# A change to a kernel

A Trainium2 kernel in raw Bass. Each change is traced through the code before it is run; then its result is given, and at the end why.

## The inputs

From the reference program:

~~~python
D_MODEL = 1024
BATCH = 1
SEQ = 256
DEPTH = 2
CHUNK = 64
Q_BLOCK = 128
HEAD_DIM = 64
EPS = 1e-6
ROPE_THETA = 500000.0
ROPE_DIMS = HEAD_DIM // 4
A_HEADS = 4
A_VDIM = 2 * HEAD_DIM
B_HEADS = 8
B_LEFT_CHUNKS = 8
B_BAND = (B_LEFT_CHUNKS + 1) * CHUNK
REL_CLIP = 128
C_HEADS = 8
BRANCH_WIDTH = 512
N_BRANCH = 3
PEER_HEADS = 8
N_KEYS = 128
N_EXPERTS = N_KEYS * N_KEYS
PEER_QDIM = 256
PEER_HALF = PEER_QDIM // 2
PEER_TOPK = 16
PEER_TOKEN_BLOCK = 128
A_QK_W = A_HEADS * 2 * HEAD_DIM
A_V_W = A_HEADS * A_VDIM
B_W = B_HEADS * HEAD_DIM
C_W = C_HEADS * HEAD_DIM
GATE_W = N_BRANCH * D_MODEL
SPLIT_SIZES = (A_QK_W, A_QK_W, A_V_W, B_W, B_W, B_W, C_W, C_W, C_W, GATE_W)
SPLIT_POINTS = tuple(int(v) for v in np.cumsum(SPLIT_SIZES)[:-1])
IN_COLS = sum(SPLIT_SIZES)
kernel_name = 'hybrid_diff_band_stickbreak_peer'
_drawn_inputs = setup_inputs
def setup_inputs(seed: int = 0) -> dict:
    key = jax.random.key(seed)
    ks = jax.random.split(key, 20)
    nrm = lambda k, shape, sc: jax.random.normal(k, shape, jnp.float32) * sc
    gain = lambda k, shape: 1.0 + 0.02 * jax.random.normal(k, shape, jnp.float32)
    return {
        'x': nrm(ks[0], (BATCH, SEQ, D_MODEL), 1.0),
        'norm1_g': gain(ks[1], (DEPTH, D_MODEL)),
        'w_in': nrm(ks[2], (DEPTH, D_MODEL, IN_COLS), D_MODEL ** -0.5),
        'a_qnorm_g': gain(ks[3], (DEPTH, HEAD_DIM)),
        'a_knorm_g': gain(ks[4], (DEPTH, HEAD_DIM)),
        'lam_q1': nrm(ks[5], (DEPTH, HEAD_DIM), 0.1),
        'lam_k1': nrm(ks[6], (DEPTH, HEAD_DIM), 0.1),
        'lam_q2': nrm(ks[7], (DEPTH, HEAD_DIM), 0.1),
        'lam_k2': nrm(ks[8], (DEPTH, HEAD_DIM), 0.1),
        'a_subln_g': gain(ks[9], (DEPTH, A_VDIM)),
        'b_qnorm_g': gain(ks[10], (DEPTH, HEAD_DIM)),
        'b_knorm_g': gain(ks[11], (DEPTH, HEAD_DIM)),
        'b_rel_bias': nrm(ks[12], (DEPTH, B_HEADS, 2 * REL_CLIP + 1), 0.1),
        'w_branch': nrm(ks[13], (DEPTH, N_BRANCH, BRANCH_WIDTH, D_MODEL), BRANCH_WIDTH ** -0.5),
        'w_out': nrm(ks[14], (DEPTH, D_MODEL, D_MODEL), D_MODEL ** -0.5),
        'norm2_g': gain(ks[15], (DEPTH, D_MODEL)),
        'peer_wq': nrm(ks[16], (DEPTH, D_MODEL, PEER_HEADS * PEER_QDIM), D_MODEL ** -0.5),
        'peer_subkeys': nrm(ks[17], (DEPTH, 2, PEER_HEADS, N_KEYS, PEER_HALF), PEER_HALF ** -0.5),
        'peer_u': nrm(ks[18], (DEPTH, N_EXPERTS, D_MODEL), D_MODEL ** -0.5),
        'peer_v': nrm(ks[19], (DEPTH, N_EXPERTS, D_MODEL), PEER_HEADS ** -0.5),
    }
def setup_inputs(seed=0):
    import zlib
    import numpy as np
    out = dict(_drawn_inputs(seed))
    spreads = {}
    factors = {'b_qnorm_g': 4.161, 'b_knorm_g': 4.197}
    for name, (base, spread) in spreads.items():
        noise = np.random.default_rng([zlib.crc32(name.encode()), seed]).standard_normal(out[name].shape)
        drawn = base * np.exp(spread * noise) if base else spread * noise
        out[name] = __import__('jax').numpy.asarray(drawn.astype(out[name].dtype))
    for name, factor in factors.items():
        out[name] = (out[name] * factor).astype(out[name].dtype)
    return out
~~~

## The kernel

This version passes the check below. Parts that the changes do not touch are left out, as marked.

~~~python
import math
from contextlib import ExitStack
import numpy as np
import concourse.bass as bass
from concourse import mybir
D, T, LAYERS = 1024, 256, 2
P = 128
TT = T // P
KC = D // P
HD = 64
A_HEADS, B_HEADS, C_HEADS = 4, 8, 8
PEER_HEADS, KEYS, TOPK = 8, 128, 16
REL = 128
SLOTS, SLOT = 4, 1024
# ... lines 15 to 21 stand in the diff
N_U = N_EARLY + 2 * FILL
N_POOL = N_U + SLOTS
N_DVE = N_LAYER - N_POOL
SPARSE = 32
DENSE = T - SPARSE
PARTS = P // SPARSE
GROUPS = DENSE // 4
RING = 4 * SPARSE // 32 - 1
GATHERS = 2 * SPARSE
FILL_DOTS = (10, 19, 28, FILL - 3, FILL - 2, FILL - 1)
STEPS = list(FILL_DOTS)
STEPS += [FILL + 2 + i for i in range(SPARSE - len(STEPS))]
FIRST_SUM = STEPS[-1] + 2 - FILL
STEPS += [FILL + FIRST_SUM + i for i in range(SPARSE)]
LAST_SUM = STEPS[-1] - FILL
EXTRA = GROUPS - FILL + 3
DOUBLED = [(u * EXTRA) // (FILL - 6) for u in range(FILL)]
def groups_of(pair):
    extra = min(DOUBLED[pair], EXTRA)
    two = pair and extra > min(DOUBLED[pair - 1], EXTRA)
    last = pair + extra
    return [(e, n) for e, n in (((0, last - 1), (1, last)) if two else ((1, last),)) if n < GROUPS]
PAIR_OF = {n: pair for pair in range(FILL) for _, n in groups_of(pair)}
BUILT = [4 * sum(1 for n in PAIR_OF if PAIR_OF[n] <= pair) for pair in range(FILL)]
ROUNDS = N_LAYER // SLOTS
N_USED = 27 + 18 + 6 + 6
UP_ORDER = (2, 0, 1)
BLOCKS = (6, 7, 0, 1, 3, 4, 8, 2, 5)
STEP_SLOTS = (2, 1) * 8
STEP_FROM = [sum(STEP_SLOTS[:i]) for i in range(17)]
EPS = 1e-6
SCALE = HD ** -0.5
NEG = -1e30
C_N1, C_N2, C_SUB, C_LAMI, C_OML, C_COS, C_SIN = 0, 8, 16, 17, 18, 19, 35
C_GAIN, C_LAM = 51, 307
C_HEAD = 563
N_PAR = 567
TOK, VV, QKT, GATE, YT, MRG, BIAS, SCR = 0, 6144, 9216, 15360, 21504, 24576, 26624, 28672
ROPE, LAMW, PAR, MASKS = MRG, MRG + 256, SCR + 3072, SCR + 3072 + 608
SRING, PTR, YSQ, YAN, UPT = 0, 1536, 2560, 3584, 4608
PQT, SSB, CAND, EQ, TOPV, TOPI, TOPF, BV, BEST_D = (
    0, 4096, 9216, 11264, 13312, 13824, 14336, 14848, 16384)
class Signal:
    def __init__(self, sem, per_layer, start=0):
        self.sem, self.per_layer, self.start = sem, per_layer, start
    def at(self, layer, n):
        return layer * self.per_layer + (self.start + n)
# ... lines 69 to 71 left out
    def one(self, ins):
        self.n += 1
# ... lines 74 to 77 left out
def build(nc, x_in, stream, w_u, w_v, subk, params, bias_in, u_rows, gain_rows, out):
# ... lines 79 to 86 left out
    with ctx:
# ... lines 88 to 110 left out
        hT_hi, hT_lo = hT[:, :, 0, :], hT[:, :, 1, :]
        hot = overlay(("hot_0", [P, 4, 3, KEYS], FR), ("hot_1", [P, 4, 3, KEYS], FR))
        (wgt,) = overlay(("wgt", [P, 2, 2, 2, DENSE], FR))
        diag, rstd_b, gsum, ginv = overlay(("diag", [P, TT, P], F), ("rstd_b", [P, T], F), ("gsum", [P, 8], F), ("ginv", [P, 8], F))
        sb("hot_or_wgt", [P, 2 * 4 * 3 * KEYS])
        x = sb("x", [P, TT, D])
        route_hi = sb("route_hi", [P, T], FR)
        route = sb("route", [P, 2, T])
        low = sb("low", [P, 4, KEYS])
        _, m_hi, m_lo = overlay(("at_tok", [P, TOK + 8], F), ("m_hi", [P, KC, T], FR), ("m_lo", [P, KC, T], FR))
        _, y_c, y_b, y_a = overlay(("at_qkt", [P, QKT], F), ("y_c", [P, 2, 4, T], FR), ("y_b", [P, 2, 4, T], FR),
                                   ("y_a", [P, 2, 4, T], FR))
        y_parts = (y_a, y_b, y_c)
        _, keep_hi, keep_lo = overlay(("at_gate", [P, GATE], F), ("keep_hi", [P, 6, 512], FR), ("keep_lo", [P, 6, 512], FR))
        _, sums_r = overlay(("at_mrg", [P, MRG + 512], F), ("sums_r", [P, 2, P], FR))
        arena = sb("arena", [P, KEYS * T])
        ps = ctx.enter_context(nc.psum_tensor("ps", [P, 8, 512], F))
        def view(off, *shape):
            n = int(np.prod(shape))
            v = arena[:, off:off + n]
            names = "abcd"[:len(shape)]
            if len(shape) == 1:
                return v
            spec = f"p ({' '.join(names)}) -> p {' '.join(names)}"
            return v.rearrange(spec, **dict(zip(names, shape)))
        tok = view(TOK, 6, TT, 512)
        vals = view(VV, 3, TT, 512)
        qkT = view(QKT, 6, 4, T)
        gates = view(GATE, 3, TT, D)
        yT = view(YT, 3, 4, T)
        merged = view(MRG, TT, D)
        bias = view(BIAS, B_HEADS, T)
        subT = view(BIAS, 16, P)
        sq = view(QKT, 8, 512)
        nsq = view(SCR, TT, D)
        cz = view(SCR, 6, 512)
        ce = view(YT, 6, 512)
        sring = view(SRING, 3, 2, 256)
        ptr = view(PTR, 2, 512)
        ysq = view(YSQ, 2, 512)
        yan = view(YAN, 2, 512)
        upt = view(UPT, 2, 512)
        pqT = view(PQT, 16, T)
        q_rest = view(CAND, 4, T)
        scores = view(SSB, TT, 16, P)
        cand = view(CAND, 8, 16, 16)
# ... lines 157 to 163 stand in the diff
        pab = pabf.bitcast(U32)
        firsts = ps[:, 1, 384:512].rearrange("p (a b) -> p a b", a=8)
        chosen = ps[:, 4:8, :].rearrange("p n (h k a) -> p (n h) k a", h=2, k=16)
        bd = view(BEST_D, TT, 128)
        rt_tok = view(0, TT, 3, P)
        keys_ps = ps[:, 6, 0:KEYS]
        def route_ps(t):
            return ps[:, (7, 5)[t], :]
        route_lo = ps[:, 6, KEYS:KEYS + T]
        g_parts = [ps[:, 4 * k:4 * k + 2, :].rearrange("p a (t s j) -> p (a t) s j", t=2, s=2) for k in range(2)]
        G = view(0, KEYS, DENSE)
# ... lines 175 to 181 stand in the diff
        scale_of = ya_rs[:, 0, 0:1]
        outT = view(8 * DENSE, 8, T)
        htmp = view(GATE, 4, 512)
        par = view(PAR, N_PAR)
        strict, from_here, ones = (view(MASKS + P * k, P) for k in range(3))
        rope_t = view(ROPE, 2, 8, 16)
        lam_w = view(LAMW, 2, HD)
        nmax, rsum, rinv = (view(MRG + 384 + 32 * k, 16, 2) for k in range(3))
        gains_loaded = sem("gains_loaded")
        w_loaded = [Signal(sem(f"w_loaded{s}"), ROUNDS * 16) for s in range(SLOTS)]
        hi_ready = Signal(sem("hi_ready"), N_LAYER, SLOTS)
        w_ready = Signal(sem("w_ready"), N_DVE, SLOTS)
        early_ready = Signal(sem("early_ready"), N_POOL)
        early_mm = Signal(sem("early_mm"), EARLY)
        early_gelu = Signal(sem("early_gelu"), EARLY, 2)
        fill_mm = Signal(sem("fill_mm"), 2 * FILL)
        fill_gelu = Signal(sem("fill_gelu"), FILL)
        fill_used = Signal(sem("fill_used"), FILL, 2)
        kept_done = Signal(sem("kept_done"), GROUPS, 4)
        w_used = Signal(sem("w_used"), N_USED)
        masks_ready = Signal(sem("masks_ready"), 1)
        y_split = Signal(sem("y_split"), 3)
        par_loaded = Signal(sem("par_loaded"), 16)
        bias_loaded = Signal(sem("bias_loaded"), 16)
        subk_loaded = Signal(sem("subk_loaded"), 16)
        constants = sem("constants")
        x_ready = [Signal(sem(f"x_ready{n}"), 16) for n in range(4)]
        v_part = Signal(sem("v_part"), 3)
        v_lows = Signal(sem("v_lows"), 4)
        outT_ready = Signal(sem("outT_ready"), 4)
        outT_mm = Signal(sem("outT_mm"), 4)
        xs_loaded = Signal(sem("xs_loaded"), 16 * PARTS)
        gain_loaded = Signal(sem("gain_loaded"), 16)
        rows_known = Signal(sem("rows_known"), 1)
        gathered = [Signal(sem(f"gathered{b}"), 16 * len(range(b, GATHERS, RING))) for b in range(RING)]
        g_taken = Signal(sem("g_taken"), GATHERS)
        hid_gelu = Signal(sem("hid_gelu"), 1)
        wgt_hi = Signal(sem("wgt_hi"), PAIRS)
        sums_moved = Signal(sem("sums_moved"), PARTS - 1)
        diag_ready = Signal(sem("diag_ready"), 1)
        spread_mm = Signal(sem("spread_mm"), 1)
        spread_ready = Signal(sem("spread_ready"), 1)
        renormed = Signal(sem("renormed"), 4)
        squared = Signal(sem("squared"), 4)
        rstd_ready = Signal(sem("rstd_ready"), 4)
# ... lines 227 to 235 left out
        gate_ev = [Signal(sem(f"gate_ev{t}"), 6) for t in range(TT)]
# ... lines 237 to 282 left out
        rt_ready = Signal(sem("rt_ready"), 2)
# ... lines 284 to 292 left out
        dve_chain, act_chain, pool_chain = sem("dve_chain"), sem("act_chain"), sem("pool_chain")
# ... lines 294 to 383 left out
        def _(pool):
# ... lines 385 to 401 left out
            with pool.Fori(0, LAYERS) as layer:
# ... lines 403 to 412 left out
                for t in range(TT):
# ... lines 414 to 423 left out
                nc.gpsimd.tensor_tensor(bias[:], bias[:],
                                        blockmask[:].unsqueeze(1).broadcast_to([P, B_HEADS, 2 * P]),
# ... lines 426 to 428 left out
                for t in range(TT):
                    inverse_root(ya_rs[:, t, :], ya_ss[:, t, :], P, ya_ssr, t + 1, ya_rsr)
                for t in range(TT):
                    inverse_root(rstd[:, t:t + 1], ssq[:, t:t + 1], D, squared, TT + t + 1, rstd_ready)
# ... lines 433 to 437 left out
                def gather(q):
                    table, s = (u_rows, q) if q < SPARSE else (w_v.rearrange("l p k n -> (l p k) n"), q - SPARSE)
# ... lines 440 to 476 left out
        def _(pe):
# ... lines 478 to 509 left out
            for layer in range(LAYERS):
# ... lines 511 to 515 left out
                def by_token(lhs, bank, n0, signal, first_wait, lhs_wait=lambda k, t: None, after=lambda k: None):
                    for k in range(4):
                        pe.wait_ge(w_ready.sem, w_ready.at(layer, n0 + k + 1))
                        for t in range(TT):
# ... lines 520 to 543 left out
                def c_transposes(ten):
                    for t in range(TT):
                        pe.wait_ge(qkv_ev.sem, qkv_ev.at(layer, 2 * (ten - 4) + t + 1))
                        side_tile(2 * (ten - 4) + t, ten, t)
                def ab_transposes(ten):
                    for t in range(TT):
# ... lines 550 to 624 left out
                def gate_slot(n):
# ... lines 626 to 630 left out
                    for t in range(TT):
# ... lines 632 to 682 left out
                for t in range(TT):
# ... lines 684 to 691 left out
                for u in range(12):
# ... lines 693 to 697 left out
                    for t in range(TT):
# ... lines 699 to 757 left out
                def route_transposes(t):
                    pe.wait_ge(rt_ready.sem, rt_ready.at(layer, t + 1))
                    transposes(route_ps(t), rt_tok[:, t, :, :].rearrange("p a b -> p (a b)"), 3
                               ).then_inc(rtT_mm.sem, 1)
                def early_slot(q, k, e, n):
                    pe.wait_ge(early_ready.sem, early_ready.at(layer, n + (e + 1)))
                    for kc in range(KC):
                        last = product(ps[:, 2 + k, e * DENSE:(e + 1) * DENSE],
                                       [w[:, 2 * k + e, kc * P:(kc + 1) * P] for w in (w_hi, w_lo)],
                                       [h[:, kc, SPARSE:T] for h in (hT_hi, hT_lo)],
# ... lines 768 to 770 left out
                with pe.Fori(0, EARLY // 2 - 1) as r:
# ... lines 772 to 775 left out
                for k in range(2):
                    pe.wait_ge(early_gelu.sem, early_gelu.at(layer, EARLY - 3 + k))
                    for e in range(2):
                        early_slot(EARLY - 2 + k, k, e, N_EARLY - SLOTS + 2 * k)
# ... lines 780 to 788 left out
                def fill_slot(u, k, e):
                    pe.wait_ge(early_ready.sem, early_ready.at(layer, u * 2 + (N_EARLY + e + 1)))
                    for kc in range(KC):
                        last = product(ps[:, 2 + k, e * DENSE:(e + 1) * DENSE],
                                       [w[:, 2 * k + e, kc * P:(kc + 1) * P] for w in (w_hi, w_lo)],
                                       [h[:, kc, SPARSE:T] for h in (hT_hi, hT_lo)],
# ... lines 795 to 803 left out
                pe.wait_ge(early_gelu.sem, early_gelu.at(layer, EARLY - 1))
# ... lines 805 to 807 left out
                pe.wait_ge(early_gelu.sem, early_gelu.at(layer, EARLY))
# ... lines 809 to 862 left out
        def _(act):
# ... lines 864 to 869 left out
            for layer in range(LAYERS):
# ... lines 871 to 879 left out
                def split(n, layer=layer):
# ... lines 881 to 887 left out
                    f(w_hi[:, n % SLOTS, :], raw[:, n % SLOTS, :], ACT.Copy).then_inc(hi_ready.sem, 1)
                def square_sums(done):
                    for t in range(TT):
# ... lines 891 to 893 left out
                def round_h(n):
                    f(h_tile(hT_hi, n), htmp[:, n, :].rearrange("p (a b) -> p a b", a=4), ACT.Copy
# ... lines 896 to 900 left out
                def take_spread():
                    act.wait_ge(spread_mm.sem, spread_mm.at(layer, 1))
                    f(rstd_b[:], ps[:, 0, 0:T], ACT.Copy).then_inc(spread_ready.sem, 1)
# ... lines 904 to 923 left out
                def take_block(cb):
                    block = BLOCKS[cb]
                    for t in range(TT):
# ... lines 927 to 933 left out
                        f(where[block][:, t, :], ps[:, bank, :], ACT.Copy, scale=rstd[:, t:t + 1]).then_inc(qkv_ev.sem, 1)
                def take_side_tile(n, ten, t):
# ... lines 936 to 938 left out
                    f(qkT[:, ten, :, t * P:(t + 1) * P], ps[:, bank, :].rearrange("p (a b) -> p a b", a=4),
                      ACT.Copy, scale=gain).then_inc(side_ev.sem, 1)
                def take_c_transposes(ten):
                    for t in range(TT):
                        take_side_tile(2 * (ten - 4) + t, ten, t)
                def take_ab_transposes(ten):
                    for t in range(TT):
# ... lines 946 to 954 left out
                def take_c_scores(c):
# ... lines 956 to 958 left out
                    f(cz[:, c, :], ps[:, 4 + c % 4, :], ACT.Copy, scale=SCALE).then_inc(side_ev.sem, 1)
# ... lines 960 to 969 left out
                def round_keep(i):
                    if i == 0:
                        act.wait_ge(masks_ready.sem, masks_ready.at(layer, 1))
                        f(sums_r[:], view(MASKS + P, 2, P), ACT.Copy)
                    act.wait_ge(keep_ready.sem, keep_ready.at(layer, i + 1))
                    f(keep_hi[:, 3 * i:3 * i + 3, :], ce[:, 3 * i:3 * i + 3, :], ACT.Copy).then_inc(keep_rounded.sem, 1)
# ... lines 976 to 978 left out
                def take_c_out(o):
                    act.wait_ge(cout_mm.sem, cout_mm.at(layer, o + 1))
                    f(yT[:, 2, 2 * o:2 * o + 2, :], ps[:, 6 + o, :].rearrange("p (a b) -> p a b", a=2),
                      ACT.Copy).then_inc(yc_ready.sem, 1)
# ... lines 983 to 1001 left out
                def take_gate(cb):
                    if cb is not None:
                        act.wait_ge(gate_mm.sem, gate_mm.at(layer, 2 * cb + 2))
                        f(gate_tile(cb, 1), ps[:, 7, :], ACT.Copy, scale=rstd[:, 1:2]).then_inc(gate_ev[1].sem, 1)
# ... lines 1006 to 1010 left out
                def take_probT(i):
# ... lines 1012 to 1016 left out
                    f(ptr[:, i % 2, 0:n], ps[:, 4 + i % 2, 0:n], ACT.Copy).then_inc(probT_ready.sem, 1)
                def take_yb(t):
                    act.wait_ge(mix_mm.sem, mix_mm.at(layer, 12 + 4 * t))
                    f(yT[:, 1, :, t * P:(t + 1) * P], ps[:, t, :].rearrange("p (a b) -> p a b", a=4), ACT.Copy
# ... lines 1021 to 1041 left out
                for t in range(TT):
# ... lines 1043 to 1052 left out
                for j in range(PARTS):
                    act.dma_start(xs[j * SPARSE:(j + 1) * SPARSE, :], x[0:SPARSE, 0, :]).then_inc(xs_loaded.sem, 16)
# ... lines 1055 to 1057 left out
                def split_e(slot, rnd, sig, count):
                    act.wait_ge(sig.sem, sig.at(layer, count))
                    act.wait_ge(w_loaded[slot].sem, w_loaded[slot].at(layer, rnd * 16 + 16))
                    f(w_hi[:, slot, :], raw[:, slot, :], ACT.Copy).then_inc(hi_ready.sem, 1)
                for n in range(N_WQ):
                    act.wait_ge(pq_mm.sem, pq_mm.at(layer, n + 1))
                    f(q_rest[:, n % 4, :], ps[:, 4 + n % 4, T:2 * T], ACT.Copy).then_inc(pq_rest.sem, 1)
                    if n + SLOTS < N_WQ:
                        split(N_STREAM - N_WQ + n + SLOTS)
                    elif n < N_WQ - 2:
                        split_e(n + SLOTS - N_WQ, N_STREAM // SLOTS, *used(N_STREAM - N_WQ + n))
                    if n == 6:
                        take_spread()
                for n in range(8):
                    act.wait_ge(s_mm.sem, s_mm.at(layer, n + 1))
                    if n == 0:
                        act.wait_ge(rstd_ready.sem, rstd_ready.at(layer, 4))
                    f(scores[:, n // 4, (n % 4) * 4:(n % 4) * 4 + 4, :],
                      ps[:, n, :].rearrange("p (a b) -> p a b", a=4), ACT.Copy, scale=rstd[:, n // 4:n // 4 + 1]
                      ).then_inc(s_ready.sem, 1)
                    if n < 4:
                        act.wait_ge(renormed.sem, renormed.at(layer, n + 1))
                        round_h(n)
                def early_pair(q, k, rnd, first=False, between=()):
                    for e in range(2):
                        sig, count = used(N_STREAM - 2 + e) if first else (early_mm, q)
                        split_e(2 * (1 - k) + e, rnd, sig, count)
                    for t in between:
                        exponents(t)
                    act.wait_ge(early_mm.sem, early_mm.at(layer, q + 1))
                    at = KEYS - N_EARLY
                    f(G[:, at:at + 2, :] if first else G[:, bass.ds(q * 2 + at, 2), :],
                      ps[:, 2 + k, 0:2 * DENSE].rearrange("p (a b) -> p a b", a=2), ACT.Gelu).then_inc(early_gelu.sem, 1)
                def early_pairs(q0, count):
                    with act.Fori(0, count // 2) as r:
                        for k in range(2):
                            early_pair(r * 2 + (q0 + k), 1 - k, r + (N_STREAM // SLOTS + (q0 + k + 1) // 2))
                def exponents(t):
                    act.wait_ge(best_ready.sem, best_ready.at(layer, t + 1))
                    f(bd[:, t, :], bd[:, t, :], ACT.Exp).then_inc(best_exp.sem, 1)
                early_pair(0, 0, N_STREAM // SLOTS, first=True)
                early_pairs(1, EARLY - 4)
                early_pair(EARLY - 3, 1, N_STREAM // SLOTS + (EARLY - 2) // 2, between=range(TT))
                early_pair(EARLY - 2, 0, N_STREAM // SLOTS + (EARLY - 1) // 2)
                def fill_split(n, sig, count):
                    split_e(n % SLOTS, (N_STREAM + N_EARLY + n) // SLOTS, sig, count)
                for e in range(2):
                    fill_split(e, early_mm, EARLY - 1)
                def take_route(t):
                    act.wait_ge(rtT_mm.sem, rtT_mm.at(layer, t + 1))
                    dense = slice(SPARSE if t == 0 else 0, P)
# ... lines 1109 to 1114 stand in the diff
                f(G[:, KEYS - 2:KEYS, :], ps[:, 3, 0:2 * DENSE].rearrange("p (a b) -> p a b", a=2), ACT.Gelu
# ... lines 1116 to 1121 stand in the diff
                        row = hot[n % 2][:, q, 1, :]
                        last = f(row, row.bitcast(F), ACT.Copy, scale=route_hi[:, SPARSE + 4 * n + q:SPARSE + 4 * n + q + 1].bitcast(F))
                    last.then_inc(hot_weighted.sem, 1)
                act.wait_ge(route_ready.sem, route_ready.at(layer, TT))
                act.sem_inc(seen_act, 1)
                for n in range(2):
                    weigh_hot(n)
                def copy_low(n):
                    act.wait_ge(g_mm.sem, g_mm.at(layer, n + 1))
                    if n:
                        act.wait_ge(g_ready.sem, g_ready.at(layer, n))
                    f(low[:], g_parts[n % 2][:, :, 1, :], ACT.Copy).then_inc(low_copied.sem, 1)
                def take_hidden(u):
                    act.wait_ge(fill_mm.sem, fill_mm.at(layer, 2 * u + 2))
                    built = BUILT[u]
                    hidden_ = ps[:, 2 + u % 2, 0:2 * DENSE].rearrange("p (a b) -> p a b", a=2)
                    last = f(hidden_[:, :, 0:built], hidden_[:, :, 0:built], ACT.Gelu)
                    if built < DENSE:
                        last = f(G[:, fill_key(u):fill_key(u) + 2, built:DENSE], hidden_[:, :, built:DENSE], ACT.Gelu)
                    last.then_inc(fill_gelu.sem, 1)
                for u in range(FILL):
                    for e in range(2):
                        if e == 1:
                            take_hidden(u)
                        for at, n in groups_of(u):
                            if at == e:
                                copy_low(n)
                                if 2 <= n + 1 < GROUPS:
                                    weigh_hot(n + 1)
                        if u == FILL - 3 and e == 1:
                            act.wait_ge(kept_done.sem, kept_done.at(layer, GROUPS))
                            act.sem_inc(seen_act, 1)
                            for k in range(2):
                                at = KEYS - N_EARLY + 2 * k
                                f(wgt[:, k, :, 0, :], G[:, at:at + 2, :], ACT.Copy).then_inc(wgt_hi.sem, 1)
                        fill_split(2 * u + e + 4, fill_mm, 2 * u + e + 1)
                def round_weights(it, k, at):
                    act.wait_ge(v_mm.sem, v_mm.at(layer, it * 2 + (k - 1)))
                    act.sem_inc(seen_act, 1)
                    f(wgt[:, k, :, 0, :], G[:, bass.ds(it * 4 + at, 2), :], ACT.Copy).then_inc(wgt_hi.sem, 1)
                    for e in range(2):
                        split_e(2 * k + e, it + (N_STREAM + N_U) // SLOTS, v_mm, it * 2 + (k - 1))
                with act.Fori(1, EARLY // 2) as it:
                    for k in range(2):
                        round_weights(it, k, KEYS - N_EARLY + 2 * k)
                for p in range(EARLY, FIRST_SUM // 2 * 2):
                    round_weights(p // 2, p % 2, 2 * (p % 2) - 2 * EARLY)
                act.wait_ge(g_taken.sem, g_taken.at(layer, SPARSE))
                act.sem_inc(seen_act, 1)
                f(hid, hid, ACT.Gelu, scale=scale_of).then_inc(hid_gelu.sem, 1)
                def gather_sums(j):
                    f(ring[j - 1][0:SPARSE, :], xs[j * SPARSE:(j + 1) * SPARSE, :], ACT.Copy).then_inc(sums_moved.sem, 1)
                with act.Fori(FIRST_SUM // 2, LAST_SUM // 2) as it:
                    for k in range(2):
                        round_weights(it, k, 2 * k - 2 * EARLY)
                for p in range(LAST_SUM // 2 * 2, PAIRS):
                    round_weights(p // 2, p % 2, 2 * (p % 2) - 2 * EARLY)
# ... lines 1179 to 1183 left out
                for n in range(4):
# ... lines 1185 to 1187 left out
                    f(v_low[:, 2 * n:2 * n + 2, :], ps[:, 2 * n:2 * n + 2, DENSE:2 * DENSE], ACT.Copy
# ... lines 1189 to 1195 left out
        def _(dve):
# ... lines 1197 to 1203 left out
            for layer in range(LAYERS):
# ... lines 1205 to 1209 left out
                def gain_tiles(which, tiles, layer=layer):
                    for n in tiles:
# ... lines 1212 to 1214 left out
                        v.tensor_tensor(htmp[:, n, :].rearrange("p (a b) -> p a b", a=4),
                                        ps[:, n, :].rearrange("p (a b) -> p a b", a=4),
                                        gain.unsqueeze(2).broadcast_to([P, 4, P]), ALU.mult).then_inc(gained.sem, 1)
# ... lines 1218 to 1226 left out
                def scale_tiles():
                    dve.wait_ge(spread_ready.sem, spread_ready.at(layer, 1))
                    dve.sem_inc(seen_dve, 1)
                    for n in range(4):
                        t = n % 2
                        tile = htmp[:, n, :].rearrange("p (a b) -> p a b", a=4)
                        v.tensor_tensor(tile, tile, rstd_b[:, t * P:(t + 1) * P].unsqueeze(1).broadcast_to([P, 4, P]),
# ... lines 1234 to 1263 left out
                def head_norm(i):
# ... lines 1265 to 1268 left out
                    last = v.tensor_tensor(z, z, qk_rs[:, i, :].unsqueeze(2).broadcast_to([P, 8, HD]), ALU.mult)
                    if ten < 2:
# ... lines 1271 to 1273 left out
                        own.one(v.tensor_tensor(z[:, :, 0:16], z[:, :, 0:16],
                                                gain.unsqueeze(1).broadcast_to([P, 8, 16]), ALU.mult).then_inc(dve_chain, 1))
# ... lines 1276 to 1280 left out
                        for j, col in enumerate((C_COS, C_SIN)):
                            tab = par[:, col + 8 * t:col + 8 * t + 8]
                            own.one(v.tensor_tensor(rope_t[:, j, :, :].rearrange("p h (a d) -> p h a d", a=2), pair,
                                                      tab.unsqueeze(1).unsqueeze(1).broadcast_to([P, 8, 2, 8]),
# ... lines 1285 to 1299 left out
                def c_keep(i):
                    dve.wait_ge(dve_chain, c_summed[i])
                    if i == 0:
                        dve.wait_ge(masks_ready.sem, masks_ready.at(layer, 1))
                        blocks = ce[:, 0:2, :].rearrange("p a (h q) -> p (a h) q", q=P)
                        v.tensor_tensor(blocks, blocks, strict.unsqueeze(1).broadcast_to([P, 8, P]), ALU.mult)
# ... lines 1306 to 1308 left out
                    v.tensor_tensor(blocks, blocks, strict.unsqueeze(1).broadcast_to([P, blocks.shape[1], P]), ALU.mult
# ... lines 1310 to 1318 left out
                def c_mask(c):
# ... lines 1320 to 1322 left out
                    v.scalar_tensor_tensor(out=blocks, in0=blocks, scalar=1.0,
                                           in1=strict.unsqueeze(1).broadcast_to([P, 512 // n, P]),
# ... lines 1325 to 1347 left out
                def score_max(i):
# ... lines 1349 to 1354 left out
                    add = (blockmask[:, off:off + n].unsqueeze(1).broadcast_to([P, 2, n]) if i < 8
# ... lines 1356 to 1380 left out
                def ya_norm(t):
                    dve.wait_ge(ya_rsr.sem, ya_rsr.at(layer, t + 1))
                    v.tensor_tensor(yan[:, t, :].rearrange("p (h d) -> p h d", h=4),
                                    ps[:, t, :].rearrange("p (h d) -> p h d", h=4),
                                    ya_rs[:, t, :].unsqueeze(2).broadcast_to([P, 4, P]), ALU.mult
# ... lines 1386 to 1419 left out
                for t in range(TT):
# ... lines 1421 to 1451 left out
                for u in range(12):
# ... lines 1453 to 1456 left out
                    if u % 2:
                        for t in range(TT):
# ... lines 1459 to 1471 left out
                    if n == 0:
                        split_merged(2)
                        split_merged(3)
                    split((N_STREAM - N_WQ - N_OUT + n + SLOTS,))
                    if n == 5:
                        gain_tiles(1, (0, 1))
                        rest_tiles(4, (0, 1))
                add_out(2)
                add_out(3)
                split((N_STREAM - N_WQ - 2 + SLOTS,))
                gain_tiles(1, (2, 3))
                rest_tiles(4, (2, 3))
                split((N_STREAM - N_WQ - 1 + SLOTS,))
                def add_rest(n):
                    dve.wait_ge(pq_rest.sem, pq_rest.at(layer, n + 1))
                    v.tensor_tensor(pqT[:, n, :], ps[:, 4 + n % 4, 0:T], q_rest[:, n % 4, :], ALU.add
                                    ).then_inc(pq_ready.sem, 1)
                for n in range(N_WQ):
                    add_rest(n)
                    if n + SLOTS < N_WQ:
                        split((N_STREAM - N_WQ + n + SLOTS,))
                    if n == 2:
                        make_diag()
                    if n == 7:
                        scale_tiles()
                rest_tiles(8, range(4))
                def top(values, best, where_):
                    for r, vals_ in enumerate(values):
                        own.one(v.max(best[r][:, 0:8], vals_).then_inc(dve_chain, 1))
                    dve.wait_ge(dve_chain, own.n)
                    for r, vals_ in enumerate(values):
                        own.one(v.max_index(where_[r][:, 0:8], best[r][:, 0:8], vals_).then_inc(dve_chain, 1))
                    dve.wait_ge(dve_chain, own.n)
                    for r, vals_ in enumerate(values):
                        own.one(v.match_replace(vals_, best[r][:, 0:8], vals_, -3.0e38).then_inc(dve_chain, 1))
                    dve.wait_ge(dve_chain, own.n)
                    for r, vals_ in enumerate(values):
                        own.one(v.max(best[r][:, 8:16], vals_).then_inc(dve_chain, 1))
                    dve.wait_ge(dve_chain, own.n)
                    for r, vals_ in enumerate(values):
                        own.one(v.max_index(where_[r][:, 8:16], best[r][:, 8:16], vals_).then_inc(dve_chain, 1))
                    dve.wait_ge(dve_chain, own.n)
                def choose(t):
                    dve.wait_ge(s_ready.sem, s_ready.at(layer, 4 * (t + 1)))
                    dve.sem_inc(seen_dve, 1)
# ... lines 1517 to 1523 stand in the diff
                                              halves[:, :, 1, :].unsqueeze(2).broadcast_to([P, 8, 16, 16]), ALU.add).then_inc(dve_chain, 1))
                    dve.wait_ge(dve_chain, own.n)
                    top([cand[:, h, :, :].rearrange("p a b -> p (a b)") for h in range(8)],
                        [bestv[:, t, h, :] for h in range(8)], [bestp[:, h, :] for h in range(8)])
                    v.tensor_tensor(bd[:, t, :].rearrange("p (h k) -> p h k", h=8), bestv[:, t, :, :],
                                    bestv[:, t, :, 0:1].broadcast_to([P, 8, 16]), ALU.subtract
                                    ).then_inc(best_ready.sem, 1)
                def places(t):
                    if t == 0:
                        dve.wait_ge(s_ready.sem, s_ready.at(layer, 8))
                        dve.sem_inc(seen_dve, 1)
                    own.one(v.tensor_scalar(pab[:, 0], bestp, 4, None, ALU.logical_shift_right).then_inc(dve_chain, 1))
                    own.one(v.tensor_scalar(pab[:, 1], bestp, 15, None, ALU.bitwise_and).then_inc(dve_chain, 1))
# ... lines 1537 to 1543 stand in the diff
                                                ALU.is_equal).then_inc(dve_chain, 1))
                        dve.wait_ge(dve_chain, own.n)
                        own.one(v.tensor_tensor(eq[:], chosen,
                                                keys[:, :, s, :].unsqueeze(2).broadcast_to([P, 8, 16, 16]),
                                                ALU.mult).then_inc(dve_chain, 1))
                        dve.wait_ge(dve_chain, own.n)
                        own.one(v.tensor_reduce(rt_tok[:, t, s, :].rearrange("p (h k) -> p h k", h=8), eq[:], AX.X,
                                                ALU.add).then_inc(dve_chain, 1))
                def weights(t):
                    dve.wait_ge(best_exp.sem, best_exp.at(layer, t + 1))
                    if t:
                        dve.wait_ge(rt_ready.sem, rt_ready.at(layer, t))
                    own.one(v.tensor_reduce(gsum[:], bd[:, t, :].rearrange("p (h k) -> p h k", h=8), AX.X, ALU.add).then_inc(dve_chain, 1))
                    dve.wait_ge(dve_chain, own.n)
                    own.one(v.reciprocal(ginv[:], gsum[:]).then_inc(dve_chain, 1))
                    dve.wait_ge(dve_chain, own.n)
                    v.tensor_tensor(rt_tok[:, t, 2, :].rearrange("p (h k) -> p h k", h=8),
                                    bd[:, t, :].rearrange("p (h k) -> p h k", h=8),
                                    ginv[:].unsqueeze(2).broadcast_to([P, 8, 16]), ALU.mult
                                    ).then_inc(rt_ready.sem, 1)
                def rows(layer=layer):
                    dve.wait_ge(dve_chain, own.n)
                    own.one(v.scalar_tensor_tensor(out=expert, in0=rt_tok[0:SPARSE, 0, 0, :], scalar=float(KEYS),
                                                   in1=rt_tok[0:SPARSE, 0, 1, :], op0=ALU.mult, op1=ALU.add
                                                   ).then_inc(dve_chain, 1))
                    dve.wait_ge(xs_loaded.sem, xs_loaded.at(layer, 16 * PARTS))
                    dve.wait_ge(gain_loaded.sem, gain_loaded.at(layer, 16))
                    own.one(v.tensor_tensor(xs, xs, ring[0], ALU.mult).then_inc(dve_chain, 1))
                    for j in range(PARTS):
                        own.one(v.tensor_copy(scale_of[j * SPARSE:(j + 1) * SPARSE, :], rstd[0:SPARSE, 0:1]).then_inc(dve_chain, 1))
                    dve.wait_ge(dve_chain, own.n)
                    for j in range(PARTS):
# ... lines 1576 to 1586 stand in the diff
                choose(1)
# ... lines 1588 to 1594 stand in the diff
                                    ).then_inc(w_ready.sem, 1)
                made = {}
                def make_hot(n):
                    tokens = slice(SPARSE + 4 * n, SPARSE + 4 * n + 4)
                    own.one(v.tensor_tensor(hot[n % 2][:, :, 0:2, :],
                                            keys_ps.unsqueeze(1).unsqueeze(1).broadcast_to([P, 4, 2, KEYS]),
                                            route[:, 0:2, tokens].rearrange("p s t -> p t s").unsqueeze(3
                                                ).broadcast_to([P, 4, 2, KEYS]), ALU.is_equal).then_inc(dve_chain, 1))
                    made[n] = own.n
                def make_rest(n):
                    tokens = slice(SPARSE + 4 * n, SPARSE + 4 * n + 4)
                    dve.wait_ge(dve_chain, made[n])
                    v.tensor_tensor(hot[n % 2][:, :, 2, :], hot[n % 2][:, :, 1, :].bitcast(F),
                                    route_lo[:, tokens].unsqueeze(2).broadcast_to([P, 4, KEYS]), ALU.mult
                                    ).then_inc(hot_ready.sem, 1)
                def add_kept(n):
                    dve.wait_ge(low_copied.sem, low_copied.at(layer, n + 1))
                    top = fill_key(PAIR_OF[n] - 1)
                    high = g_parts[n % 2][:, :, 0, top:KEYS]
                    own.one(v.tensor_tensor(high, high, low[:, :, top:KEYS], ALU.add).then_inc(dve_chain, 1))
                    made[-1] = own.n
                def add_late(n):
                    top = fill_key(PAIR_OF[n] - 1)
                    v.tensor_tensor(G[:, 0:top, 4 * n:4 * n + 4],
                                    g_parts[n % 2][:, :, 0, :].rearrange("p t j -> p j t")[:, 0:top, :],
                                    low[:].rearrange("p t j -> p j t")[:, 0:top, :], ALU.add).then_inc(g_ready.sem, 1)
                def keep(n):
                    dve.wait_ge(dve_chain, made[-1])
                    top = fill_key(PAIR_OF[n] - 1)
                    kept = G[:, top:KEYS, 4 * n:4 * n + 4]
                    v.tensor_tensor(kept, kept, g_parts[n % 2][:, :, 0, :].rearrange("p t j -> p j t")[:, top:KEYS, :],
                                    ALU.mult).then_inc(kept_done.sem, 1)
                def weigh_fill(u):
                    built = BUILT[u]
                    dve.wait_ge(g_ready.sem, g_ready.at(layer, built // 4))
                    dve.wait_ge(fill_gelu.sem, fill_gelu.at(layer, u + 1))
                    pair = G[:, fill_key(u):fill_key(u) + 2, 0:built]
                    v.tensor_tensor(pair, pair, ps[:, 2 + u % 2, 0:2 * DENSE].rearrange("p (a b) -> p a b", a=2)[:, :, 0:built],
                                    ALU.mult).then_inc(fill_used.sem, 1)
                def route_rest(t):
                    dve.wait_ge(route_ready.sem, route_ready.at(layer, t + 1))
                    own.one(v.tensor_tensor(route_lo[:, t * P:(t + 1) * P], route_ps(t)[:, 2 * P:3 * P],
                                            route_hi[:, t * P:(t + 1) * P].bitcast(F), ALU.subtract).then_inc(dve_chain, 1))
                own.one(v.tensor_copy(keys_ps, iota[:]).then_inc(dve_chain, 1))
                route_rest(0)
                dve.wait_ge(dve_chain, own.n)
# ... lines 1641 to 1646 left out
                dve.wait_ge(early_gelu.sem, early_gelu.at(layer, EARLY))
                def weigh(p):
                    k = p % 2
                    at = KEYS - N_EARLY + 2 * p if p < EARLY else 2 * (p - EARLY)
# ... lines 1651 to 1661 left out
                def share_out():
                    dve.wait_ge(hid_gelu.sem, hid_gelu.at(layer, 1))
                    own.one(v.tensor_tensor(hid, hid, share, ALU.mult).then_inc(dve_chain, 1))
                    dve.wait_ge(dve_chain, own.n)
                def add_rows(s):
                    q = SPARSE + s
# ... lines 1668 to 1676 left out
                def add_sums(j):
                    part = xs[0:SPARSE, :]
# ... lines 1679 to 1681 left out
                    else:
                        dve.wait_ge(sums_moved.sem, sums_moved.at(layer, j))
                        dve.wait_ge(dve_chain, own.n)
                        part = ring[j - 1][0:SPARSE, :]
                    own.one(v.tensor_tensor(x[0:SPARSE, 0, :], x[0:SPARSE, 0, :], part, ALU.add).then_inc(dve_chain, 1))
# ... lines 1687 to 1705 left out
                for p in range(2, PAIRS):
# ... lines 1707 to 1711 left out
                    if FILL + p in STEPS:
                        q = STEPS.index(FILL + p)
                        if q < SPARSE:
                            dot(q)
                        else:
                            add_rows(q - SPARSE)
# ... lines 1718 to 1721 left out
                own.one(v.memset(outT[:, :, 0:SPARSE], 0.0).then_inc(dve_chain, 1))
                dve.wait_ge(dve_chain, own.n)
                def turn(n):
                    dve.wait_ge(v_lows.sem, v_lows.at(layer, n + 1))
                    v.tensor_tensor(outT[:, 2 * n:2 * n + 2, SPARSE:T], ps[:, 2 * n:2 * n + 2, 0:DENSE],
                                    v_low[:, 2 * n:2 * n + 2, :], ALU.add).then_inc(outT_ready.sem, 1)
                def add_experts(half):
                    dve.wait_ge(outT_mm.sem, outT_mm.at(layer, 2 * half + 2))
                    dve.sem_inc(seen_dve, 1)
                    for t in range(TT):
# ... lines 1732 to 1747 left out
def kernel(x, norm1_g, w_in, a_qnorm_g, a_knorm_g, lam_q1, lam_k1, lam_q2, lam_k2, a_subln_g, b_qnorm_g,
# ... lines 1749 to 1771 left out
    def everywhere(a):
        return np.broadcast_to(a[:, None, :], (L, P, a.shape[-1]))
# ... lines 1774 to 1777 left out
    def table(a):
        return np.broadcast_to(a.astype(f32).reshape(TT, P, 8).transpose(1, 0, 2).reshape(1, P, 16), (L, P, 16))
# ... lines 1780 to 1782 left out
    params = np.concatenate([
# ... lines 1784 to 1786 left out
        np.broadcast_to(lam_init.astype(f32)[:, None, None], (L, P, 1)),
        np.broadcast_to((1.0 - lam_init).astype(f32)[:, None, None], (L, P, 1)),
# ... lines 1789 to 1793 left out
    arrays = {
        "x": arr(x).reshape(TT, P, D).transpose(1, 0, 2), "stream": stream, "w_u": w_u, "w_v": w_v, "subk": subk,
# ... lines 1796 to 1803 left out
    out = nc.dram_tensor("out_0", (P, TT, D), mybir.dt.float32, kind="ExternalOutput").ap()
# ... lines 1805 to 1807 left out
~~~

## The check

Each version is built for the chip and then run in the instruction-level simulator with its race detector on. The run must end, and the outputs must be finite and agree with the reference within bounds. A version can fail by a data race, a semaphore race, a deadlock, NaN or inf, wrong values, a read of memory that it has not written, or a refusal by the build. The simulator fills memory that was never written with NaN and refuses most reads of bytes that still belong to an earlier tile. The race detector takes semaphore waits and drains, with what follows from them, as order. Queue order serves between TensorE's matmuls and transposes, except in the row-tile case below; on another engine it does not order a compute instruction's write after an earlier compute instruction's read, whatever the distance. It also counts as data races, when nothing orders them, two engines on one PSUM bank and 32-partition quadrant, reads included; two matmuls from different row tiles of one tiling mode into one bank and quadrant; and two Pool instructions in which different Q7 cores both read or both write the same 16 partitions, the cores being counted from each operand's start partition. A wait on an engine's compute instruction covers its earlier compute instructions. Most reads of SBUF or PSUM bytes last written under another tensor's name are refused, padding included.

## Change 1, to the kernel above

~~~diff
--- before.py
+++ after.py
@@ -15,7 +15,7 @@
 N_QKV, N_GATE, N_BR, N_OUT, N_WQ = 36, 24, 12, 8, 16
 N_STREAM = N_QKV + N_GATE + N_BR + N_OUT + N_WQ
 PAIRS = KEYS // 2
-EARLY = 24
+EARLY = 22
 FILL = PAIRS - EARLY
 N_EARLY = 2 * EARLY
 N_LAYER = N_STREAM + 4 * PAIRS
@@ -157,7 +157,7 @@
         eq = view(EQ, 8, 16, 16)
         topv = view(TOPV, TT, 16, 16)
         topi = view(TOPI, TT, 16, 16).bitcast(U32)
-        topf = view(TOPF, TT, 16, 16)
+        topf = ps[:, 0, 0:256].rearrange("p (a b) -> p a b", a=16)
         bestv = view(BV, TT, 8, 16)
         bestp = ps[:, 1, 0:128].rearrange("p (a b) -> p a b", a=8).bitcast(U32)
         pabf = ps[:, 1, 128:384].rearrange("p (s a b) -> p s a b", s=2, a=8)
@@ -175,7 +175,7 @@
         spare = [view(KEYS * DENSE + D * i, D) for i in range(RING + 1)]
         xs, ring = spare[2], spare[:2] + spare[3:]
         v_low = view(0, 8, DENSE)
-        expert = view(EQ, P)[0:SPARSE, :]
+        expert = ps[0:SPARSE, 0, 256:256 + P]
         row_of = route[:, 0, 0:SPARSE].bitcast(U32)
         share = route[:, 1, 0:SPARSE]
         hid = qk_rs[:].rearrange("p a b -> p (a b)")[:, 0:SPARSE]
@@ -1109,6 +1109,10 @@
                     f(route[:, :, t * P + dense.start:(t + 1) * P],
                       route_ps(t)[:, 0:2 * P].rearrange("p (a b) -> p a b", a=2)[:, :, dense], ACT.Copy)
                     f(route_hi[:, t * P:(t + 1) * P], route_ps(t)[:, 2 * P:3 * P], ACT.Copy).then_inc(route_ready.sem, 1)
+                def take_shares():
+                    act.wait_ge(rt_ready.sem, rt_ready.at(layer, 1))
+                    for j in range(PARTS):
+                        f(share[j * SPARSE:(j + 1) * SPARSE, :], rt_tok[0:SPARSE, 0, 2, j * SPARSE:(j + 1) * SPARSE], ACT.Copy)
                 for t in range(TT):
                     take_route(t)
                 act.wait_ge(early_mm.sem, early_mm.at(layer, EARLY))
@@ -1116,6 +1120,7 @@
                   ).then_inc(early_gelu.sem, 1)
                 for e in range(2):
                     fill_split(2 + e, early_mm, EARLY)
+                take_shares()
                 def weigh_hot(n):
                     act.wait_ge(hot_ready.sem, hot_ready.at(layer, n + 1))
                     for q in range(4):
@@ -1517,7 +1522,7 @@
                     top([scores[:, t, ch, :] for ch in range(16)], [topv[:, t, ch, :] for ch in range(16)],
                         [topi[:, t, ch, :] for ch in range(16)])
                     halves = topv[:, t, :, :].rearrange("p (h s) k -> p h s k", s=2)
-                    own.one(v.tensor_copy(topf[:, t, :, :], topi[:, t, :, :]).then_inc(dve_chain, 1))
+                    own.one(v.tensor_copy(topf, topi[:, t, :, :]).then_inc(dve_chain, 1))
                     own.one(v.tensor_copy(firsts, halves[:, :, 0, :]).then_inc(dve_chain, 1))
                     dve.wait_ge(dve_chain, own.n)
                     own.one(v.tensor_tensor(cand[:], firsts.unsqueeze(3).broadcast_to([P, 8, 16, 16]),
@@ -1537,7 +1542,7 @@
                     dve.wait_ge(dve_chain, own.n)
                     own.one(v.tensor_copy(pabf, pab).then_inc(dve_chain, 1))
                     dve.wait_ge(dve_chain, own.n)
-                    keys = topf[:, t, :, :].rearrange("p (h s) k -> p h s k", s=2)
+                    keys = topf.rearrange("p (h s) k -> p h s k", s=2)
                     for s in range(2):
                         own.one(v.tensor_tensor(chosen, pabf[:, s].unsqueeze(3).broadcast_to([P, 8, 16, 16]),
                                                 iota[:, 0:16].unsqueeze(1).unsqueeze(1).broadcast_to([P, 8, 16, 16]),
@@ -1576,11 +1581,6 @@
                         last = v.tensor_scalar(row_of[j * SPARSE:(j + 1) * SPARSE, :],
                                                expert[:, j * SPARSE:(j + 1) * SPARSE], float(layer * KEYS * KEYS), None, ALU.add)
                     last.then_inc(rows_known.sem, 1)
-                def shares():
-                    dve.wait_ge(rt_ready.sem, rt_ready.at(layer, 1))
-                    for j in range(PARTS):
-                        own.one(v.tensor_copy(share[j * SPARSE:(j + 1) * SPARSE, :],
-                                              rt_tok[0:SPARSE, 0, 2, j * SPARSE:(j + 1) * SPARSE]).then_inc(dve_chain, 1))
                 choose(0)
                 places(0)
                 rows()
@@ -1588,7 +1588,6 @@
                 places(1)
                 weights(0)
                 weights(1)
-                shares()
                 def split_e(n, slot):
                     dve.wait_ge(hi_ready.sem, hi_ready.at(layer, N_STREAM + N_U + n + 1))
                     v.tensor_tensor(w_lo[:, slot, :], raw[:, slot, :], w_hi[:, slot, :].bitcast(F), ALU.subtract
~~~

### Trace

1. The hunks, in order.
 - `EARLY = 22`: `FILL` goes 40 to 42, `N_EARLY` 48 to 44, and with them the step lists, group schedule and signal sizes.
 - `topf` moves from the arena to `ps[:, 0, 0:256]`, shape [P, 16, 16], with no `t` index.
 - `expert` moves from `view(EQ, P)` to `ps[0:SPARSE, 0, 256:384]`.
 - `take_shares` is defined on the Scalar queue: wait `rt_ready` 1, then four copies into `share`.
 - `take_shares()` is called after `fill_split(2 + e, ...)`.
 - In `choose`, the copy writes `topf`; in `places`, `keys` is a view of `topf`.
 - `shares` and its call leave the Vector queue.

2. Do the counts still close at `EARLY = 22`? `PAIRS` is 64, so `FILL` is 42 and `N_U` is 44 + 84 = 128, the same sum as 48 + 80. `N_POOL` and `N_DVE` are therefore unchanged. `FILL_DOTS` becomes (10, 19, 28, 39, 40, 41). The 26 further dots are 44..69, `FIRST_SUM` is 69 + 2 - 42 = 29, the sums are 71..102, and `LAST_SUM` is 60. With 40 they were also 29 and 60. The last step, 102, corresponds to p = 60, below 64.

3. Is every group still built before `kept_done` is awaited? `GROUPS` is 56 and `EXTRA` is 56 - 42 + 3 = 17. Pair 0 gives group 0. `DOUBLED` is 17u/36 rounded down, which rises by at most one per pair, so no group is skipped. At pair 36 it reaches 17, giving group 53; pairs 37 and 38 give 54 and 55; pair 39 would give 56, which `n < GROUPS` drops. The wait is at `FILL - 3` = 39, after pair 38. `BUILT[38]` is 224, equal to `DENSE`. Those counts close.

4. Do the early loops keep slot and key positions? `early_pairs(1, 18)` makes nine trips of two, covering q = 1..18; q = 19 and 20 follow explicitly, and the last Gelu follows `early_mm` 22. In `round_weights`, p = 22 has it = 11, k = 0, at = -44, so the key is 44 - 44 = 0; p = 27 has it = 13 and at = 2 - 44, so key 10, which equals 2 * (27 - 22). `Fori(1, 11)` ends at p = 21, meeting `range(22, 28)`. The fill rounds start at (96 + 44) / 4 = 35, a whole number. No mismatch appears.

5. Is PSUM bank 0 free when `topf` is written? The Scalar queue reads bank 0 at n = 0 of the score loop, ending with `s_ready`. `choose(0)` waits for `s_ready` 4, so the bank 0 product and its read are complete. Early products use `ps[:, 2 + k, ...]`; route transposes use banks 7 and 5; `chosen` uses 4 to 7. `g_parts[0]` takes banks 0 and 1 later: its one-hot inputs come from `make_hot` and `make_rest`, which follow the routing code on the Vector queue. Exact waits in the g products are in lines left out. The printed accesses show no second engine in bank 0 during routing.

6. Can dropping the `t` index overwrite keys still needed? The calls are `choose(0)`, `places(0)`, `rows()`, `choose(1)`, `places(1)`. The multiplication in `places(0)` increments `dve_chain`, and `rows` opens with `dve.wait_ge(dve_chain, own.n)`. The write in `choose(1)` comes after that wait. The single buffer is sufficient for order.

7. Is `expert` legal and written before use? `scalar_tensor_tensor` writes 128 fp32 columns on partitions 0..31, with both inputs in SBUF. `dve.wait_ge(dve_chain, own.n)` stands between it and the `tensor_scalar` that reads it. Columns 256:384 do not meet 0:256, and 384 is below the bank's 512. The read has one tensor input, and its result goes to `row_of` in SBUF. This closes by those waits.

8. Does `take_shares` race? Its source is `rt_tok[0:32, 0, 2, ...]`, written by `weights(0)`, whose last instruction increments `rt_ready`; the wait for 1 covers it. Its destination is columns 0:32 of `route[:, 1]`. `take_route(0)` starts at column 32, so the bytes are disjoint. The reader is `share_out`, after `hid_gelu`, a later Scalar instruction, so that wait covers the copies. The next Vector use of the arena's first bytes, `add_late(0)`, follows `low_copied`, also later on the Scalar queue. Removing `shares` removes four `dve_chain` increments together with their four `own.one` counts. The remaining waits keep their totals.

9. Are the new operands of the key lookup legal? The line is `v.tensor_tensor(eq[:], chosen, keys[:, :, s, :]...broadcast_to(...), ALU.mult)`. `chosen` is `ps[:, 4:8, :]`, PSUM. `keys` is now a view of `topf`, also PSUM. Before the change it was an arena view, so there was one PSUM input. The Trainium skill's PSUM page states that a VectorE instruction may take at most one tensor input from PSUM, and that a second is read as zeros with no error reported. `keys` is the second input, a full tensor pattern and not a pointer scalar, so the exceptions do not apply.

10. Is that particular to this line? The neighbouring candidate sum takes `firsts` from PSUM and `halves` from SBUF. The `is_equal` takes `pabf` from PSUM and `iota`. `add_kept` takes `g_parts` and the copied `low`. Each of them keeps to one. The changed multiplication is alone in having two.

11. What follows with zeros? For t = 0, s = 0, `eq` is all 0, so `rt_tok[:, 0, 0, :]` reduces to 0; s = 1 gives 0 too. `expert` is then 0 * 128 + 0 = 0, and `row_of` is layer * 16384 for all sparse tokens and choices. The dense path compares keys with `route`, copied from the same zeros, so all weights land on expert 0. Everything stays finite and in bounds, but the expert sum is for the wrong rows. No later line restores the keys.

12. Weighing: counts, bank order, buffer reuse and the moved shares close. The two-PSUM-input multiplication is met on every schedule, in the first layer, at `places(0)`. By the stated behaviour it ends in finite wrong outputs. A refusal of the operand at build is the alternative, but no printed line shows such a check. The forecast is wrong values.

Verdict before the run: it gives wrong values (chance of passing: 13 in 100).

### Result

The version was refused by the build.

~~~text
AssertionError: tensor_tensor: in0 and in1 cannot both be in PSUM; an instruction reads at most one non-scalar input from PSUM (copy one to SBUF first)
  line 1804, in kernel: build(nc, *args, out)
  line 1200, in build: @block.vector
  line 1585, in _: places(0)
  line 1551, in places: own.one(v.tensor_tensor(eq[:], chosen,
~~~

## Trying a fix

Step 9 found this fault: the refused `tensor_tensor` of `places(0)` has in0 `chosen` in banks 4 to 7 and in1 `keys` in bank 0. One must come from SBUF. Exchanging `eq` and `chosen` supplies that and keeps `topf` in PSUM.

~~~diff
--- before.py
+++ after.py
@@ -1545,13 +1545,13 @@
                     keys = topf.rearrange("p (h s) k -> p h s k", s=2)
                     for s in range(2):
-                        own.one(v.tensor_tensor(chosen, pabf[:, s].unsqueeze(3).broadcast_to([P, 8, 16, 16]),
+                        own.one(v.tensor_tensor(eq[:], pabf[:, s].unsqueeze(3).broadcast_to([P, 8, 16, 16]),
                                                 iota[:, 0:16].unsqueeze(1).unsqueeze(1).broadcast_to([P, 8, 16, 16]),
                                                 ALU.is_equal).then_inc(dve_chain, 1))
                         dve.wait_ge(dve_chain, own.n)
-                        own.one(v.tensor_tensor(eq[:], chosen,
+                        own.one(v.tensor_tensor(chosen, eq[:],
                                                 keys[:, :, s, :].unsqueeze(2).broadcast_to([P, 8, 16, 16]),
                                                 ALU.mult).then_inc(dve_chain, 1))
                         dve.wait_ge(dve_chain, own.n)
-                        own.one(v.tensor_reduce(rt_tok[:, t, s, :].rearrange("p (h k) -> p h k", h=8), eq[:], AX.X,
+                        own.one(v.tensor_reduce(rt_tok[:, t, s, :].rearrange("p (h k) -> p h k", h=8), chosen, AX.X,
                                                 ALU.add).then_inc(dve_chain, 1))
                 def weights(t):
~~~

Compare, product and reduction now each take one PSUM input, with the same values and counts. The second compare overwrites `eq` after the wait on the first product; the second product overwrites `chosen` after a wait that counts the first reduction. The last reduction precedes `rt_ready`, so the route transposes follow it, and the wait in `weights(0)` orders `keys_ps`. The remaining risk is a fault of `EARLY = 22` or of the moved shares in left-out lines. Chance of passing: 83 in 100.

The patched version passed the check.

The run confirms that exchanging the roles of `eq` and `chosen` cures the fault, with `topf` and `expert` still in PSUM. It adds no wait and no instruction, and gives up no part of the change. The pass covers `EARLY = 22`, the moved shares and the exchange together; no run tested any of them alone, and the patched version was not run on a chip. The printed lines show no other instruction to mend.

## Why change 1 failed

The deciding rule is the limit of one PSUM tensor input for a VectorE instruction, which the Trainium skill's PSUM page states and the build enforces on `tensor_tensor`. Before the change `topf = view(TOPF, TT, 16, 16)` lay in the SBUF arena, which kept the product legal. The product itself was not edited: its view `keys` followed `topf` into PSUM.

On a chip. The build refuses this version, so no program exists and nothing reaches a chip.

The trace in hindsight. Step 9 found the line and named the two PSUM inputs correctly. The error is in step 12, which forecasts wrong values from the zeros that step 11 supposes, and sets the refusal aside: "A refusal of the operand at build is the alternative, but no printed line shows such a check." The silent reading of zeros is what the PSUM page gives for an instruction that executes; it was taken as the way this check would report the case. The refusal, though named, was set aside because no check for it is printed. Yet the check lists a refusal by the build among its failures, and both operands are fixed views of `ps`, so their memory is known when the instruction is made. A broken operand rule of that kind belongs under refusal first; the tracing of zero keys in step 11 describes a run that never started.

To carry over. When a buffer moves from SBUF to PSUM, check every VectorE instruction that reads it, through renamed views too, for another tensor input in PSUM; pointer scalars and the inputs of the exempt match pairs do not count. With both operands of a `tensor_tensor` fixed when the kernel is built, expect a refusal before wrong values.
